# A change to a kernel

A Trainium2 kernel in raw Bass. Each change is traced through the code before it is run; then its result is given, and at the end why.

## The inputs

From the reference program:

~~~python
D_MODEL = 1024
BATCH = 1
SEQ = 1024
DEPTH = 1
CHUNK = 64
Q_BLOCK = 128
EPS = 1e-6
NEG_INF = -1e30
MLA_HEADS = 4
MLA_NOPE = 128
MLA_ROPE = 64
MLA_V = 128
Q_LORA = 256
KV_LORA = 128
ROPE_THETA = 10000.0
RWKV_HEADS = 8
RWKV_HD = 64
RWKV_W = RWKV_HEADS * RWKV_HD
DECAY_LORA = 64
AAA_LORA = 64
GATE_LORA = 128
LNX_EPS = 64e-5
MLA_OUT = MLA_HEADS * MLA_V
MIX_W = MLA_OUT + RWKV_W
MLA_IN = Q_LORA + KV_LORA + MLA_ROPE
RWKV_IN = 3 * RWKV_W + DECAY_LORA + AAA_LORA + GATE_LORA
IN_COLS = MLA_IN + RWKV_IN
MEM_TOKENS = 256
XA_HEADS = 4
XA_HD = D_MODEL // XA_HEADS
PEER_HEADS = 8
N_KEYS = 128
N_EXPERTS = N_KEYS * N_KEYS
PEER_TOPK = 16
PEER_QDIM = 256
PEER_HALF = PEER_QDIM // 2
TOKEN_BLOCK = 128
kernel_name = "hybrid_mla_rwkv7_peer_block"
~~~

The reference program's inputs, by name, type and shape:

~~~text
x: float32 [1, 1024, 1024]
mem: float32 [1, 256, 1024]
positions: int32 [1, 1024]
norm_mix_g: float32 [1, 1024]
w_in: float32 [1, 1024, 2240]
shift_mu: float32 [1, 1792]
q_norm_g: float32 [1, 256]
kv_norm_g: float32 [1, 128]
w_uq: float32 [1, 256, 768]
w_ukv: float32 [1, 128, 1024]
rw_w0: float32 [1, 512]
rw_w_up: float32 [1, 64, 512]
rw_a0: float32 [1, 512]
rw_a_up: float32 [1, 64, 512]
rw_g_up: float32 [1, 128, 512]
rw_k_k: float32 [1, 512]
rw_k_a: float32 [1, 512]
rw_r_k: float32 [1, 8, 64]
rw_lnx_w: float32 [1, 512]
rw_lnx_b: float32 [1, 512]
w_out: float32 [1, 1024, 1024]
norm_xa_g: float32 [1, 1024]
norm_mem_g: float32 [1, 1024]
xa_wq: float32 [1, 1024, 1024]
xa_wk: float32 [1, 1024, 1024]
xa_wv: float32 [1, 1024, 1024]
xa_wo: float32 [1, 1024, 1024]
norm_ffn_g: float32 [1, 1024]
peer_wq: float32 [1, 1024, 2048]
peer_keys: float32 [1, 8, 2, 128, 128]
expert_u: float32 [1, 16384, 1024]
expert_v: float32 [1, 16384, 1024]
final_norm_g: float32 [1024]
~~~

## The kernel

This version passes the check below. Parts that the changes do not touch are left out, as marked.

~~~python
from contextlib import ExitStack
import concourse.bass as bass
import numpy as np
from concourse import mybir
F32 = mybir.dt.float32
I32 = mybir.dt.int32
U32 = mybir.dt.uint32
ALU = mybir.AluOpType
ACT = mybir.ActivationFunctionType
AX = mybir.AxisListType
P = 128
D = 1024
# ... lines 13 to 29 left out
TOPK = 16
# ... lines 31 to 52 left out
    def sb(self, name, shape, dt=F32):
        return self.stack.enter_context(self.nc.sbuf_tensor(f"{self.name}_{name}", shape, dt))
# ... lines 55 to 189 left out
def project_in_stage(nc, consts, normed, w_full, w_half, feats_d, feats64_d):
    with Stage(nc, "pin") as st:
# ... lines 192 to 256 left out
        def _(dve):
            def shift(i, rows, mu):
                nc.vector.tensor_tensor(diff[0:rows, :], raw[i][0:rows, 0:T], raw[i][0:rows, 1:T + 1], ALU.subtract)
                dve.drain()
                nc.vector.scalar_tensor_tensor(out=shifted[i][0:rows, :], in0=diff[0:rows, :], scalar=mu,
                                               in1=raw[i][0:rows, 1:T + 1],
                                               op0=ALU.mult, op1=ALU.add).then_inc(shift_done, 1)
# ... lines 264 to 286 left out
def mla_prepare_stage(nc, consts, feats, feats_d, feats64_d, positions, cos, sin, krope):
    with Stage(nc, "mprep") as st:
# ... lines 289 to 332 left out
        def _(dve):
            def reduce_angle(out, quarter):
                nc.vector.tensor_scalar(out[:, :], ang[:, :], float(1.0 / TWO_PI), 0.25 * quarter, ALU.mult, ALU.add)
                dve.drain()
                nc.vector.tensor_scalar(cos[:, :], out[:, :], ROUNDER, -ROUNDER, ALU.add, ALU.add)
                dve.drain()
                nc.vector.scalar_tensor_tensor(out=out[:, :], in0=cos[:, :], scalar=-TWO_PI_A, in1=ang[:, :],
                                               op0=ALU.mult, op1=ALU.add)
                dve.drain()
                for part in (TWO_PI_B, TWO_PI_C):
                    nc.vector.scalar_tensor_tensor(out=out[:, :], in0=cos[:, :], scalar=-part, in1=out[:, :],
                                                   op0=ALU.mult, op1=ALU.add)
                    dve.drain()
                if quarter:
                    nc.vector.tensor_scalar(out[:, :], out[:, :], float(np.pi / 2), None, ALU.add)
# ... lines 348 to 369 left out
            nc.vector.tensor_tensor(krope[:, :], krope[:, :], krot[:, :], ALU.add)
def mla_stage(nc, consts, feats, cos, sin, krope, mix, w_q, w_kv):
# ... lines 372 to 375 left out
    before = [sum(groups[:i]) for i in range(NT + 1)]
    with Stage(nc, "mla") as st:
# ... lines 378 to 505 left out
        def _(dve):
# ... lines 507 to 528 left out
            with dve.Fori(0, MLA_HEADS) as h:
# ... lines 530 to 535 left out
                nc.vector.tensor_tensor(qr[:, :], qr[:, :], qrot[:, :], ALU.add).then_inc(rope_done, 1)
# ... lines 537 to 544 left out
def rwkv_stage(nc, consts, feats_d, feats64_d, w_up_d, a_up_d, g_up_d, mix):
    decay = float(np.exp(-0.5))
    W = PAIRS * P
    with Stage(nc, "rwkv") as st:
# ... lines 549 to 816 left out
        def _(dve):
            inc(nc.vector.memset(flat(state[0]), 0.0), "state")
            inc(nc.vector.memset(flat(state[1]), 0.0), "done")
            with dve.Fori(0, NT) as t:
                w = Tile(dve, t)
                w.wait("pre", 1)
                nc.vector.tensor_tensor(sgw[:, :, :], bank[0][:, :, :], cols_over(consts, "w0", PAIRS, P),
                                        ALU.add).then_inc(per_tile["biased"][0], 1)
                w.wait("pre", 2)
                inc(nc.vector.tensor_tensor(al[:, :, :], bank[1][:, :, :], cols_over(consts, "a0", PAIRS, P), ALU.add),
                    "biased")
                w.wait("sig", 1)
                nc.vector.tensor_tensor_scan(flat(cum), consts["scanmask"][:, :], flat(sgw), 0.0, ALU.mult, ALU.add)
# ... lines 830 to 836 left out
                nc.vector.scalar_tensor_tensor(out=ta[:, :, :], in0=al[:, :, :], scalar=-1.0,
                                               in1=cols_over(consts, "ka", PAIRS, P), op0=ALU.add, op1=ALU.mult)
                dve.drain()
                inc(nc.vector.scalar_tensor_tensor(out=k2[:, :, :], in0=ta[:, :, :], scalar=1.0, in1=rkv[:, 4:8, :],
                                                   op0=ALU.add, op1=ALU.mult), "k2")
# ... lines 842 to 870 left out
                for e in range(2):
# ... lines 872 to 876 left out
                    nc.vector.scalar_tensor_tensor(out=xi[e][:, :, :], in0=tmp[0][:, :, :], scalar=-1.0,
                                                   in1=over_heads(consts["ident"][:, :]), op0=ALU.mult, op1=ALU.add)
                    inc(nc.vector.scalar_tensor_tensor(out=yi[e][:, :, :], in0=tmp[1][:, :, :], scalar=-1.0,
                                                       in1=over_heads(consts["ident"][:, :]), op0=ALU.mult,
                                                       op1=ALU.add), "inv")
# ... lines 882 to 890 left out
                for c in range(2):
# ... lines 892 to 899 left out
                    inc(nc.vector.tensor_tensor(flat(at[c]), flat(at[c]), flat(diag[c]), ALU.add), "at")
                w.wait("q_mm", 1)
                inc(nc.vector.tensor_tensor(q1[:, :, :], bank[4][:, :, :], ktrt[:, :, 1, :], ALU.add), "q1")
                for c in range(2):
                    w.wait("chain", c + 1)
                    inc(nc.vector.tensor_tensor(flat(state[1 - c]), flat(bank[6 + c]), flat(es[c]), ALU.add), "state")
                w.wait("mean", 1)
                w.wait("y", 1)
                inc(nc.vector.scalar_tensor_tensor(out=flat(yc), in0=flat(bank[0]), scalar=-1.0 / CH, in1=flat(ysb),
                                                   op0=ALU.mult, op1=ALU.add), "yc")
# ... lines 910 to 916 left out
                nc.vector.tensor_tensor(yc[:, :, :], yc[:, :, :], cols_over(consts, "lnb", PAIRS, P), ALU.add)
                dve.drain()
                nc.vector.tensor_tensor(flat(yc), flat(yc), flat(bonus), ALU.add)
# ... lines 920 to 922 left out
def residual_stage(nc, name, weights, acts, hT, load=None):
    with Stage(nc, name) as st:
# ... lines 925 to 955 left out
        def _(dve):
# ... lines 957 to 959 left out
            with dve.Fori(0, KC // 2) as g:
                for i in range(2):
                    dve.wait_ge(mm_done, g * 2 + (i + 1))
                    h = hT[:, bass.ds(g * 2 + i, 1), :].rearrange("p a t -> p (a t)")
                    nc.vector.tensor_tensor(h, h, ps[i][:, :, :].rearrange("p a t -> p (a t)"),
                                            ALU.add).then_inc(added, 1)
# ... lines 966 to 1124 left out
            pe.wait_ge(keys_ready, 16)
            with pe.Fori(0, n_tiles // 2) as g:
                for i in range(2):
                    pe.wait_ge(w_ready[i], g * 16 + 16)
                    pe.wait_ge(q_ready, g * 2 + (i + 1))
                    for kc in range(KC):
                        for h in range(2):
                            last = nc.tensor.matmul(ps[i][:, h, :], w[i][:, kc, :],
                                                    acts[:, kc, h * HALF:(h + 1) * HALF],
                                                    start=(kc == 0), stop=(kc == KC - 1))
                    last.then_inc(q_mm, 1)
                    pe.wait_ge(q_ready, g * 2 + (i + 3))
                    pe.wait_ge(s_ready, g * 2 + (i + 1))
                    for t in range(NT):
                        last = nc.tensor.matmul(ss[i][:, t, :], q[i][:, t * P:(t + 1) * P],
                                                keys[:, bass.ds(g * 2 + i, 1), :].rearrange("p a k -> p (a k)"),
                                                start=True, stop=True)
                    last.then_inc(s_mm, 1)
        @block.scalar
        def _(act):
            act.nop().then_inc(q_ready, 2)
            with act.Fori(0, n_tiles // 2) as g:
                for i in range(2):
                    act.wait_ge(q_mm, g * 2 + (i + 1))
                    act.wait_ge(s_ready, g * 2 + (i + 1))
                    nc.scalar.activation(q[i][:, :], ps[i][:, :, :].rearrange("p a t -> p (a t)"),
                                         ACT.Copy).then_inc(q_ready, 1)
        @block.vector
        def _(dve):
            dve.nop().then_inc(s_ready, 2)
            for i in range(2):
                dve.nop().then_inc(stored[i], 16)
            with dve.Fori(0, n_tiles // 2) as g:
                for i in range(2):
                    dve.wait_ge(s_mm, g * 2 + (i + 1))
                    dve.wait_ge(stored[i], g * 16 + 16)
                    nc.vector.tensor_copy(s[i][:, :, :].rearrange("p a t -> p (a t)"),
                                          ss[i][:, :, :].rearrange("p a t -> p (a t)")).then_inc(s_ready, 1)
def to_tokens_stage(nc, consts, hT, acts, h_d, hn_d):
    with Stage(nc, "tok") as st:
        rows = [st.sb(f"rows{i}", [P, D]) for i in range(4)]
        ps = [st.psum(f"ps{i}", [P, KC, P]) for i in range(4)]
        full, taken = st.sem("full"), st.sem("taken")
        stored = [st.sem(f"stored{i}") for i in range(4)]
        block = st.block()
        work = [(src, dst, t) for t in range(NT) for src, dst in ((hT, h_d), (acts, hn_d))]
        @block.tensor
        def _(pe):
            for n, (src, _, t) in enumerate(work):
                if n >= 4:
                    pe.wait_ge(taken, n - 3)
                for kc in range(KC):
                    last = nc.tensor.transpose(ps[n % 4][:, kc, :], src[:, kc, t * P:(t + 1) * P],
                                               consts["ident"][:, :])
                last.then_inc(full, 1)
        @block.scalar
        def _(act):
            for n in range(len(work)):
                act.wait_ge(full, n + 1)
                if n >= 4:
                    act.wait_ge(stored[n % 4], 16 * (n // 4))
                nc.scalar.activation(rows[n % 4][:, :], ps[n % 4][:, :, :].rearrange("p a b -> p (a b)"),
                                     ACT.Copy).then_inc(taken, 1)
        @block.sync
        def _(sp):
            for n, (_, dst, t) in enumerate(work):
                sp.wait_ge(taken, n + 1)
                sp.dma_start(dst[t], rows[n % 4][:, :]).then_inc(stored[n % 4], 16)
            for i in range(4):
                sp.wait_ge(stored[i], 16 * (len(work) // 4))
def experts_stage(nc, consts, scores_d, h_d, hn_d, final_g, expert_u, expert_v, out):
    RING = 8
    LOW = -3.0e38
    heads = NT * PH
    with Stage(nc, "exp") as st:
        sc = [st.sb(f"sc{i}", [P, 2, NK]) for i in range(2)]
        scw = st.sb("scw", [P, 2, NK])
        vals, ix, ixf = st.sb("vals", [P, 2, TOPK]), st.sb("ix", [P, 2, TOPK], U32), st.sb("ixf", [P, 2, TOPK])
        cand, candw = st.sb("cand", [P, TOPK, TOPK]), st.sb("candw", [P, TOPK * TOPK])
        cv = [st.sb(f"cv{i}", [P, TOPK]) for i in range(2)]
# ... lines 1205 to 1210 stand in the diff
        gates = [st.sb(f"gates{i}", [P, TOPK]) for i in range(2)]
        pre, coef = st.sb("pre", [P, TOPK]), st.sb("coef", [P, TOPK])
        u = [st.sb(f"u{i}", [P, D]) for i in range(RING)]
        v = [st.sb(f"v{i}", [P, D]) for i in range(RING)]
        hn, h, acc, junk, rows = (st.sb(x, [P, D]) for x in ("hn", "h", "acc", "junk", "rows"))
        fg, ss, std = st.sb("fg", [P, D]), st.sb("ss", [P, 1]), st.sb("std", [P, 1])
        u_ready = [st.sem(f"u_ready{i}") for i in range(RING)]
        v_ready = [st.sem(f"v_ready{i}") for i in range(RING)]
        sc_ready = [st.sem(f"sc_ready{i}") for i in range(2)]
        u_used, v_used, idx_ready = st.sem("u_used"), st.sem("v_used"), st.sem("idx_ready")
        cv_ready, gate_exp, pre_ready, gelu_ready = (st.sem(x) for x in ("cv_ready", "gate_exp", "pre_ready",
                                                                         "gelu_ready"))
        hn_ready, h_ready, hn_used, h_used = (st.sem(x) for x in ("hn_ready", "h_ready", "hn_used", "h_used"))
        fg_ready, iota_ready, ss_ready, std_ready, rows_ready, stored = (
            st.sem(x) for x in ("fg_ready", "iota_ready", "ss_ready", "std_ready", "rows_ready", "stored"))
        block = st.block()
        @block.sync
        def _(sp):
            for i in range(2):
                sp.dma_start(sc[i][:, :, :], scores_d[i]).then_inc(sc_ready[i], 16)
            sp.dma_start(fg[:, :], final_g.broadcast_to([P, D])).then_inc(fg_ready, 16)
            with sp.Fori(1, heads // 2) as g:
                for i in range(2):
                    sp.wait_ge(idx_ready, g * 2 + (i - 1))
                    sp.dma_start(sc[i][:, :, :], scores_d[bass.ds(g * 2 + i, 1)].rearrange(
                        "a p w k -> p (a w) k")).then_inc(sc_ready[i], 16)
            sp.wait_ge(idx_ready, heads - 1)
            sp.dma_start(sc[0][:, :, :], scores_d[0]).then_inc(sc_ready[0], 16)
        @block.scalar
        def _(act):
            def gate(i, m):
                act.wait_ge(cv_ready, m)
                nc.scalar.activation(gates[i][:, :], cv[i][:, :], ACT.Exp, bias=nmax[:, i:i + 1],
                                     accum_out=gsum[:, i:i + 1]).then_inc(gate_exp, 1)
            gate(0, 1)
            with act.Fori(0, NT) as t:
                act.wait_ge(h_used, t + 1)
                act.dma_start(h[:, :], h_d[bass.ds(t, 1)].rearrange("a p d -> (a p) d")).then_inc(h_ready, 16)
                act.wait_ge(hn_used, t + 1)
                act.dma_start(hn[:, :], hn_d[bass.ds(t, 1)].rearrange("a p d -> (a p) d")).then_inc(hn_ready, 16)
                with act.Fori(0, PH // 2) as g:
                    for i in range(2):
                        n = t * PH + g * 2 + i
                        act.wait_ge(pre_ready, n + 1)
                        nc.scalar.activation(coef[:, :], pre[:, :], ACT.Gelu).then_inc(gelu_ready, 1)
                        gate(1 - i, n + 2)
                act.wait_ge(ss_ready, t + 1)
                nc.scalar.activation(std[:, :], ss[:, :], ACT.Sqrt, bias=consts["eps"][:, 0:1],
                                     scale=1.0 / D).then_inc(std_ready, 1)
                act.wait_ge(rows_ready, t + 1)
                act.dma_start(out[bass.ds(t * P, P), :], rows[:, :]).then_inc(stored, 16)
            act.wait_ge(stored, 16 * NT + 16)
# ... lines 1263 to 1276 stand in the diff
        @block.vector
        def _(dve):
# ... lines 1279 to 1286 stand in the diff
                for w in range(2):
                    nc.vector.max_index(ix[:, w, 0:8], vals[:, w, 0:8], sc[i][:, w, :])
                    nc.vector.match_replace(scw[:, w, :], vals[:, w, 0:8], sc[i][:, w, :], LOW)
                dve.drain()
                for w in range(2):
                    nc.vector.max(vals[:, w, 8:16], scw[:, w, :])
                dve.drain()
                for w in range(2):
                    nc.vector.max_index(ix[:, w, 8:16], vals[:, w, 8:16], scw[:, w, :])
                nc.vector.tensor_tensor(cand[:, :, :], vals[:, 0, :].unsqueeze(2).broadcast_to([P, TOPK, TOPK]),
                                        vals[:, 1, :].unsqueeze(1).broadcast_to([P, TOPK, TOPK]), ALU.add)
                dve.drain()
                flat = cand[:, :, :].rearrange("p a b -> p (a b)")
                nc.vector.max(cv[i][:, 0:8], flat)
                nc.vector.tensor_copy(ixf[:, :, :], ix[:, :, :])
                dve.drain()
                nc.vector.tensor_scalar(nmax[:, i:i + 1], cv[i][:, 0:1], -1.0, None, ALU.mult)
                nc.vector.max_index(ci[:, 0:8], cv[i][:, 0:8], flat)
                nc.vector.match_replace(candw[:, :], cv[i][:, 0:8], flat, LOW)
                dve.drain()
                nc.vector.max(cv[i][:, 8:16], candw[:, :]).then_inc(cv_ready, 1)
                dve.drain()
                nc.vector.max_index(ci[:, 8:16], cv[i][:, 8:16], candw[:, :])
                dve.drain()
                nc.vector.tensor_scalar(place[:, 0, :], ci[:, :], 4, None, ALU.logical_shift_right)
                nc.vector.tensor_scalar(place[:, 1, :], ci[:, :], 15, None, ALU.bitwise_and)
                dve.drain()
                nc.vector.tensor_copy(placef[:, :, :], place[:, :, :])
                dve.drain()
                nc.vector.tensor_tensor(sel[:, :, :, :], placef[:, :, :].unsqueeze(3).broadcast_to([P, 2, TOPK, TOPK]),
                                        iota[:, :].unsqueeze(1).unsqueeze(1).broadcast_to([P, 2, TOPK, TOPK]),
                                        ALU.is_equal)
                dve.drain()
                nc.vector.tensor_tensor(sel[:, :, :, :], sel[:, :, :, :],
                                        ixf[:, :, :].unsqueeze(2).broadcast_to([P, 2, TOPK, TOPK]), ALU.mult)
                dve.drain()
                nc.vector.tensor_reduce(e12[:, :, :], sel[:, :, :, :], AX.X, ALU.add)
                dve.drain()
                nc.vector.scalar_tensor_tensor(out=idx[i][:, :], in0=e12[:, 0, :], scalar=float(NK), in1=e12[:, 1, :],
                                               op0=ALU.mult, op1=ALU.add).then_inc(idx_ready, 1)
            def gate_scale(i, m):
                dve.wait_ge(gate_exp, m)
                nc.vector.reciprocal(gsum[:, i:i + 1], gsum[:, i:i + 1])
                dve.drain()
                nc.vector.tensor_scalar(gates[i][:, :], gates[i][:, :], gsum[:, i:i + 1], None, ALU.mult)
            dve.wait_ge(iota_ready, 1)
            nc.vector.tensor_copy(iota[:, :], iota_i[:, :])
            dve.nop().then_inc(u_used, RING)
            dve.nop().then_inc(hn_used, 1)
# ... lines 1336 to 1342 stand in the diff
                dve.drain()
                dve.wait_ge(hn_ready, t * 16 + 16)
                dve.wait_ge(h_ready, t * 16 + 16)
                nc.vector.tensor_copy(acc[:, :], h[:, :]).then_inc(h_used, 1)
                with dve.Fori(0, PH // 2) as g:
                    for i in range(2):
                        n = t * PH + g * 2 + i
                        for j in range(TOPK):
                            dve.wait_ge(u_ready[j % RING], n * 32 + (16 * (j // RING + 1)))
                            last = nc.vector.tensor_tensor_reduce(junk[:, :], u[j % RING][:, :], hn[:, :], 1.0, 0.0,
                                                                  ALU.mult, ALU.add, pre[:, j:j + 1])
                            last.then_inc(u_used, 1)
                            dve.drain()
                        dve.nop().then_inc(pre_ready, 1)
                        search(1 - i, t * 64 + g * 16 + (16 + 16 * i))
                        dve.wait_ge(gelu_ready, n + 1)
                        nc.vector.tensor_tensor(coef[:, :], coef[:, :], gates[i][:, :], ALU.mult)
                        gate_scale(1 - i, n + 2)
                        dve.drain()
                        for j in range(TOPK):
                            dve.wait_ge(v_ready[j % RING], n * 32 + (16 * (j // RING + 1)))
                            nc.vector.scalar_tensor_tensor(out=acc[:, :], in0=v[j % RING][:, :],
                                                           scalar=coef[:, j:j + 1], in1=acc[:, :], op0=ALU.mult,
                                                           op1=ALU.add).then_inc(v_used, 1)
                            dve.drain()
                dve.nop().then_inc(hn_used, 1)
                nc.vector.tensor_tensor_reduce(junk[:, :], acc[:, :], acc[:, :], 1.0, 0.0, ALU.mult, ALU.add,
                                               ss[:, :]).then_inc(ss_ready, 1)
# ... lines 1371 to 1376 stand in the diff
def build(nc, a, out):
    with ExitStack() as ctx:
        def sb(name, shape, dt=F32):
            return ctx.enter_context(nc.sbuf_tensor(name, shape, dt))
        consts = {"cols": sb("cols", [P, NCOLS]), "ones": sb("ones", [P, P]), "eps": sb("eps", [P, 2]),
                  "ident": sb("ident", [P, P]), "headones": sb("headones", [P, P]), "rot": sb("rot", [ROPE, P]),
                  "mask4": sb("mask4", [P, 4, P]), "level": sb("level", [P, 6, P]), "lower": sb("lower", [P, P]),
                  "upper0": sb("upper0", [P, P]), "scanmask": sb("scanmask", [P, 4 * P])}
        feats_d = nc.dram_tensor("feats_d", (NF, P, T), F32).ap()
        feats64_d = nc.dram_tensor("feats64_d", (3, 64, T), F32).ap()
        scores_d = nc.dram_tensor("scores_d", (NT * PH, P, 2, NK), F32).ap()
        h_d = nc.dram_tensor("h_d", (NT, P, D), F32).ap()
        hn_d = nc.dram_tensor("hn_d", (NT, P, D), F32).ap()
        build_constants(nc, consts, a["cols"], a["final_norm_g"])
        late = ctx.enter_context(ExitStack())
        acts = late.enter_context(nc.sbuf_tensor("acts", [P, KC, T], F32))
        with ExitStack() as front:
            xT = front.enter_context(nc.sbuf_tensor("xT", [P, KC, T], F32))
            norm_stage(nc, consts, "nmix", xT, "mix", acts, T, load=a["x"])
            project_in_stage(nc, consts, acts, a["w_in"], a["w_in64"], feats_d, feats64_d)
        with ExitStack() as mla:
            feats = mla.enter_context(nc.sbuf_tensor("feats", [P, 3, T], F32))
            cos = mla.enter_context(nc.sbuf_tensor("cos", [ROPE, T], F32))
            sin = mla.enter_context(nc.sbuf_tensor("sin", [ROPE, T], F32))
            krope = mla.enter_context(nc.sbuf_tensor("krope", [ROPE, T], F32))
            mla_prepare_stage(nc, consts, feats, feats_d, feats64_d, a["positions"], cos, sin, krope)
            mla_stage(nc, consts, feats, cos, sin, krope, acts, a["w_uq"], a["w_ukv"])
        if STOP == "mla":
            return dump(nc, acts, out)
        rwkv_stage(nc, consts, feats_d, feats64_d, a["rw_w_up"], a["rw_a_up"], a["rw_g_up"], acts)
        if STOP == "rwkv":
            return dump(nc, acts, out)
        hT = late.enter_context(nc.sbuf_tensor("hT", [P, KC, T], F32))
        residual_stage(nc, "out", a["w_out"], acts, hT, load=a["x"])
        if STOP == "h1":
            return dump(nc, hT, out)
        with ExitStack() as cross:
            memn = cross.enter_context(nc.sbuf_tensor("memn", [P, KC, MEM], F32))
            oT = cross.enter_context(nc.sbuf_tensor("oT", [P, KC, T], F32))
            norm_stage(nc, consts, "nmem", memn, "mem", memn, MEM, load=a["mem"])
            norm_stage(nc, consts, "nxa", hT, "xa", acts, T)
            cross_attention_stage(nc, consts, acts, memn, oT, a["xa_wq"], a["xa_wk"], a["xa_wv"])
            residual_stage(nc, "xo", a["xa_wo"], oT, hT)
        if STOP == "h2":
            return dump(nc, hT, out)
        norm_stage(nc, consts, "nffn", hT, "ffn", acts, T)
        expert_scores_stage(nc, consts, acts, a["peer_wq"], a["peer_keys"], scores_d)
        to_tokens_stage(nc, consts, hT, acts, h_d, hn_d)
        late.close()
        experts_stage(nc, consts, scores_d, h_d, hn_d, a["final_norm_g"], a["expert_u"], a["expert_v"], out)
def dump(nc, buf, out):
    with Stage(nc, "dump") as st:
        s = st.sem("s")
        block = st.block()
        @block.sync
        def _(sp):
            sp.dma_start(out.rearrange("(k p) t -> p k t", p=P), buf[:, 0:8, :]).then_inc(s, 16)
            sp.wait_ge(s, 16)
def layout(inputs):
    def blocks(w, n):
        k = w.shape[0] // P
        return np.ascontiguousarray(w.reshape(k, P, w.shape[1] // n, n).transpose(2, 1, 0, 3))
    def vec(name, rows=P):
        return np.asarray(inputs[name]).reshape(-1, rows).T
    a = {k: np.asarray(v) for k, v in inputs.items()}
    w_in = a["w_in"][0]
    m = Q_LORA + KV_LORA
    r = m + ROPE
    out = {"x": np.ascontiguousarray(a["x"][0].T).reshape(KC, P, T)}
    out["positions"] = a["positions"]
    out["w_in"] = blocks(np.concatenate([w_in[:, 0:m], w_in[:, r:r + 3 * RW], w_in[:, r + 3 * RW + 128:]], 1), P)
    out["w_in64"] = blocks(np.concatenate([w_in[:, m:r], w_in[:, r + 3 * RW:r + 3 * RW + 128]], 1), 64)
    cols = np.zeros((P, NCOLS), np.float32)
    def put(name, part):
        cols[0:part.shape[0], COLS[name]:COLS[name] + part.shape[1]] = part
    for name, key in (("mix", "norm_mix_g"), ("xa", "norm_xa_g"), ("mem", "norm_mem_g"), ("ffn", "norm_ffn_g"),
                      ("w0", "rw_w0"), ("a0", "rw_a0"), ("kk", "rw_k_k"), ("ka", "rw_k_a"), ("rk", "rw_r_k"),
                      ("lnw", "rw_lnx_w"), ("lnb", "rw_lnx_b"), ("qg", "q_norm_g"), ("kvg", "kv_norm_g")):
        put(name, vec(key))
    mu = a["shift_mu"][0]
# ... lines 1457 to 1486 left out
~~~

## The check

Each version is built for the chip and then run in the instruction-level simulator with its race detector on. The run must end, and the outputs must be finite and agree with the reference within bounds. A version can fail by a data race, a semaphore race, a deadlock, NaN or inf, wrong values, a read of memory that it has not written, or a refusal by the build. The simulator fills memory that was never written with NaN and refuses most reads of bytes that still belong to an earlier tile. The race detector takes semaphore waits and drains, with what follows from them, as order. Queue order serves between TensorE's matmuls and transposes, except in the row-tile case below; on another engine it does not order a compute instruction's write after an earlier compute instruction's read, whatever the distance. It also counts as data races, when nothing orders them, two engines on one PSUM bank and 32-partition quadrant, reads included; two matmuls from different row tiles of one tiling mode into one bank and quadrant; and two Pool instructions in which different Q7 cores both read or both write the same 16 partitions, the cores being counted from each operand's start partition. A wait on an engine's compute instruction covers its earlier compute instructions. Most reads of SBUF or PSUM bytes last written under another tensor's name are refused, padding included.

## Change 1, to the kernel above

~~~diff
--- before.py
+++ after.py
@@ -1205,6 +1205,7 @@
         ci, place, placef = st.sb("ci", [P, TOPK], U32), st.sb("place", [P, 2, TOPK], U32), st.sb("placef", [P, 2, TOPK])
         sel = st.sb("sel", [P, 2, TOPK, TOPK])
         e12 = st.sb("e12", [P, 2, TOPK])
+        spacer = st.sb("spacer", [P, 1])
         iota_i, iota = st.sb("iota_i", [P, TOPK], I32), st.sb("iota", [P, TOPK])
         idx = [st.sb(f"idx{i}", [P, TOPK], U32) for i in range(2)]
         nmax, gsum = st.sb("nmax", [P, 2]), st.sb("gsum", [P, 2])
@@ -1263,14 +1264,17 @@
         @block.gpsimd
         def _(pool):
             nc.gpsimd.iota(iota_i[:, :], [[1, TOPK]], base=0, channel_multiplier=0).then_inc(iota_ready, 1)
+            nc.gpsimd.memset(spacer[:, :], 0.0).then_inc(iota_ready, 1)
+            pool.wait_ge(iota_ready, 2)
             with pool.Fori(0, heads // 2) as g:
                 for i in range(2):
                     for table, ring, ready, used in ((expert_u, u, u_ready, u_used), (expert_v, v, v_ready, v_used)):
                         for j in range(TOPK):
                             if j == 0:
                                 pool.wait_ge(idx_ready, g * 2 + (i + 1))
-                            pool.wait_ge(iota_ready, 1)
-                            pool.wait_ge(used, g * (2 * TOPK) + (i * TOPK + j + 1))
+                            if j % 4 == 0:
+                                pool.wait_ge(used, g * (2 * TOPK) + (i * TOPK + j + 4))
+                                nc.gpsimd.tensor_tensor(spacer[:, :], spacer[:, :], spacer[:, :], ALU.add)
                             pool.indirect_dma_start(ring[j % RING][:, :], None, table,
                                                     bass.IndirectOffsetOnAxis(ap=idx[i][:, j:j + 1], axis=0)
                                                     ).then_inc(ready[j % RING], 16)
@@ -1279,8 +1283,8 @@
             def search(i, first):
                 k = first
                 dve.drain()
-                dve.wait_ge(fg_ready, 16)
                 dve.wait_ge(sc_ready[i], k)
+                nc.vector.memset(junk[:, 0:1], 0.0)
                 for w in range(2):
                     nc.vector.max(vals[:, w, 0:8], sc[i][:, w, :])
                 dve.drain()
@@ -1336,7 +1340,6 @@
             dve.nop().then_inc(h_used, 1)
             dve.nop().then_inc(stored, 16)
             dve.nop().then_inc(v_used, RING)
-            dve.wait_ge(fg_ready, 16)
             search(0, 16)
             gate_scale(0, 1)
             with dve.Fori(0, NT) as t:
@@ -1371,6 +1374,7 @@
                 dve.wait_ge(std_ready, t + 1)
                 nc.vector.reciprocal(std[:, :], std[:, :])
                 dve.drain()
+                dve.wait_ge(fg_ready, 16)
                 dve.wait_ge(stored, t * 16 + 16)
                 nc.vector.scalar_tensor_tensor(out=rows[:, :], in0=acc[:, :], scalar=std[:, 0:1], in1=fg[:, :],
                                                op0=ALU.mult, op1=ALU.mult).then_inc(rows_ready, 1)
~~~

### Trace

1. The diff, hunk by hunk.
- Experts stage: new SBUF tensor `spacer`, [P, 1] F32.
- Pool: a memset of `spacer` increments `iota_ready`, and `pool.wait_ge(iota_ready, 2)` follows. In the gather loop `pool.wait_ge(iota_ready, 1)` goes. The per-gather wait on `used` becomes one wait per four gathers with `j + 4`, followed by `nc.gpsimd.tensor_tensor(spacer, spacer, spacer, ALU.add)`.
- `search`: the `fg_ready` wait goes, and a memset of `junk[:, 0:1]` enters after the `sc_ready` wait.
- Vector prologue: the `fg_ready` wait goes.
- Vector epilogue: `dve.wait_ge(fg_ready, 16)` enters before `rows` is computed.

2. Does the coarser `used` wait protect the ring? Let c = n*16 + j. `u_used` and `v_used` start at RING = 8, so gather c needs c-7 consumptions, or used >= c+1. The new wait at c divisible by 4 is used >= c+4, which is what gather c+3 needs. At c=0 it is 4 and at c=4 it is 8, both met by the initial nop. At c=8 it is 12, so four rows are consumed before slots 0 to 3 are refilled. At a middle trip, n=5 and j=8 give c=88 and a wait for 92, so 84 rows are consumed and gather 91 reuses row 83's slot. For the last head, j=12 follows the same arithmetic. The slots are protected.

3. Can that stricter wait deadlock? At c=12 the u wait needs 8 consumed rows, all from gathers 0 to 7, already issued. At n=1, j=0 it needs 12 u rows of head 0, all issued. v at n=1, j=0 needs 12 v rows of head 0, and Vector consumes those after `search` and the gate, which need nothing from Pool beyond u of head 0. At n=1, u j=8 needs four u rows of head 1; gathers j 0 to 7 were issued earlier. No cycle appears.

4. Are the ready counts still exact? Each `u_ready[s]` has one gather in flight, since a refill follows the slot's consumption. Vector waits n*32 + 16 or + 32, the full count. This agrees with the Trainium skill's DMA page, which asks for one semaphore per in-flight slot.

5. `iota_ready` now has two increments. Vector waits for 1 and reads `iota_i`. Could the memset meet it first? Both increments belong to one engine, and the check lets a wait on an engine's instruction cover earlier ones, so value 1 is iota's increment and `iota_i` is covered. Pool's wait for 2 also covers the memset before the first spacer read. `spacer` is initialised under its own name.

6. `fg` is read only in the epilogue's `in1=fg[:, :]`, and the new wait stands before it, on every t. The removed early waits guarded no other read of `fg`. One load of 16 satisfies it permanently.

7. The `junk` memset: `search` begins with `dve.drain()`, so the last `tensor_tensor_reduce` write to `junk` has finished. The drains within `search` put the memset ahead of later writes to `junk`. No other engine touches it.

8. The spacer add: what orders one against the next? In the first trip, u: at j=0 the wait is used >= 4, add number one reads and writes `spacer`, then four gathers issue. At j=4 the wait is used >= 8, already met by `dve.nop().then_inc(u_used, RING)`. Add number two then reads and writes the same bytes. The add carries no `then_inc`, there is no Pool drain, and the used value 8 depends on nothing Pool did after add one.

9. Could the gathers in between order them? They read `idx` and write `u`; Pool does not wait for their completion before j=4. Queue order on Pool is not accepted for a compute instruction's write after an earlier compute instruction's read, whatever the distance. Operands and dtype are legal: F32 in SBUF on Pool. The Trainium skill's GPSIMD page says completion does not hold back the next Pool instruction; each core here handles its own partitions, so the cross-core stale read it warns of does not arise, but the check orders only by waits and drains. Add two's write against add one's read and write is unordered. At v j=0 and j=4 of head 0 the waits for 4 and 8 are again met by Vector's starting nop.

10. Weighing: ring counts, readiness, `fg` and `junk` close. The `spacer` adds do not; the pair at u j=0 and j=4 of head 0 is unordered on every schedule. The double increment of `iota_ready` is a weaker suspicion, closed by same-engine coverage. The forecast is a data race on `spacer`, with a residual chance that the detector grants order through the intervening Pool gathers.

Verdict before the run: it fails with a data race (chance of passing: 19 in 100).

### Result

The version failed with a data race.

~~~text
RaceCondition: Single-core race (core 0)
READ(exp_spacer) without proper synchronization with prior op WRITE(exp_spacer) which is Pool instruction #182, but this READ is only synchronized with Pool instructions through #181.
Prior Instruction I-3684 :  PL TensorTensor wait:S[exp_u_used]>=R[Pool_tmp_3681] out=[dt.float32@exp_spacer_set:[[1, 128], [1, 1]]] in=[dt.float32@exp_spacer_set:[[1, 128], [1, 1]], dt.float32@exp_spacer_set:[[1, 128], [1, 1]]] op=AluOpType.add 
Current Instruction I-3700 :  PL TensorTensor wait:S[exp_u_used]>=R[Pool_tmp_3697] out=[dt.float32@exp_spacer_set:[[1, 128], [1, 1]]] in=[dt.float32@exp_spacer_set:[[1, 128], [1, 1]], dt.float32@exp_spacer_set:[[1, 128], [1, 1]]] op=AluOpType.add 
~~~

## Trying a fix

Step 8 found this fault. I-3684, Pool instruction #182, is the earlier add and wrote `exp_spacer`; I-3700 is the next add, whose read is synchronized only through #181. A repair must order each add behind its predecessor; a drain after the add does so without a new count.

~~~diff
--- before.py
+++ after.py
@@ -1276,4 +1276,5 @@
                                 pool.wait_ge(used, g * (2 * TOPK) + (i * TOPK + j + 4))
                                 nc.gpsimd.tensor_tensor(spacer[:, :], spacer[:, :], spacer[:, :], ALU.add)
+                                pool.drain()
                             pool.indirect_dma_start(ring[j % RING][:, :], None, table,
                                                     bass.IndirectOffsetOnAxis(ap=idx[i][:, j:j + 1], axis=0)
~~~

Every add is now followed by a Pool drain, so the next add's read and write of `spacer` are ordered, across both tables, both `i` and the loop's back edge. The first add still follows the memset through `iota_ready` 2. No semaphore count or space changes, and the drain waits only for earlier Pool work, whose waits are already met. What remains is a hidden fault in the four-gather `used` wait, which the recount does not show. Chance of passing: 90 in 100.

The patched version passed the check.

The pass confirms that a drain after each add closes the reported pair, with the coarser `used` waits and the moved `fg_ready` wait kept; the patched version was not run on a chip. The patch cures the fault. It gives up the freedom of an add to overlap the gathers that follow it. A drain just before each add would also separate the adds.

## Why change 1 failed

The deciding rule comes from the check: a wait or a drain makes order, and Pool queue order does not supply it between an add and the next one. Before the change the gather loop held no compute instruction, so no buffer there was read and rewritten by Pool.

The checker objects here; on a chip, by the Trainium skill's GPSIMD page, each core starts the next instruction after finishing its own share, and every add uses the same partitions from the same start.

The trace in hindsight. The forecast was right. Step 8 decided it, and step 9 carried it to a data race. Step 9 spelled out "Add two's write against add one's read and write", while the message reports add two's READ against add one's WRITE, a pair that step 8 had prepared. The result settles the doubt in step 10: the gathers in between give the adds no order. It fits step 5 on the memset being covered. The failing run did not test the closures of steps 2, 3, 6 and 7; the patched version passed with those hunks in place, which agrees with them.

To carry over. When a Pool compute instruction that reads and rewrites its own buffer is added inside a loop, look for a drain, or a wait that its completion leads to, directly or through another engine, before the buffer is next used; a wait that another engine's starting count already meets gives none.
